# Transformer forward pass: feed-forward blocks around a recurrent-and-attention mixer

A Trainium2 kernel in raw Bass, and a series of changes to it. Each change is traced through the code, then its result is given.

The kernel runs `NB = 3 * depth` blocks; each layer is a feed-forward block, a mixer that joins a gated linear recurrence with causal attention, and a second feed-forward block. Weight tiles stream through a ring of four slots: sync loads `raw`, the scalar engine writes its rounded part `whi`, gpsimd writes the remainder `wlo`, and the tensor engine multiplies both parts against split operands such as `xh` and `xl`. PSUM is divided into four pairs of banks, and outside attention every product or statistic is a numbered unit that takes one pair. The semaphores `lo_ready`, `hi_ready`, `raw_full` and `slots_used` order the ring, and `psum_free` orders the pairs. The scalar and vector engines read the units out, apply norms, gates and softmax, and update the residual `h`, which sync stores at the end.

## The inputs

The reference program's inputs, by name, type and shape:

~~~text
x: float32 [1, 512, 1024]
meta_tokens: float32 [16, 1024]
ffn1_pre_g: float32 [2, 1024]
ffn1_w_gate: float32 [2, 1024, 2816]
ffn1_w_up: float32 [2, 1024, 2816]
ffn1_w_down: float32 [2, 2816, 1024]
ffn1_post_g: float32 [2, 1024]
mix_pre_g: float32 [2, 1024]
w_in: float32 [2, 1024, 1696]
lru_conv_w: float32 [2, 4, 512]
lru_conv_b: float32 [2, 512]
lru_w_a: float32 [2, 8, 64, 64]
lru_b_a: float32 [2, 512]
lru_w_x: float32 [2, 8, 64, 64]
lru_b_x: float32 [2, 512]
lru_lambda: float32 [2, 512]
mla_q_norm_g: float32 [2, 384]
mla_w_uq: float32 [2, 384, 768]
mla_kv_norm_g: float32 [2, 256]
mla_w_ukv: float32 [2, 256, 1024]
lru_out_g: float32 [2, 512]
mla_out_g: float32 [2, 512]
w_out: float32 [2, 1024, 1024]
mix_post_g: float32 [2, 1024]
ffn2_pre_g: float32 [2, 1024]
ffn2_w_gate: float32 [2, 1024, 2816]
ffn2_w_up: float32 [2, 1024, 2816]
ffn2_w_down: float32 [2, 2816, 1024]
ffn2_post_g: float32 [2, 1024]
~~~

## The kernel

This version passes the check below. Parts that the changes do not touch are left out, as marked.

~~~python
from contextlib import ExitStack
import numpy as np
import concourse.bass as bass
from concourse import mybir
F32 = mybir.dt.float32
F32R = mybir.dt.float32r
BF16 = mybir.dt.bfloat16
ALU = mybir.AluOpType
ACT = mybir.ActivationFunctionType
AX = mybir.AxisListType
P = 128
EPS = 1e-6
LRU_C = 8.0
N_META = 16
SEQ = 512
T = N_META + SEQ
HALF = T // 2
D = 1024
DC = D // P
CONV = 4
W = 512
WC = W // P
HEADS = 8
NOPE = 64
ROPE = 32
VD = 64
QL = 384
QC = QL // P
KVL = 256
KVC = KVL // P
ROPE_THETA = 10000.0
RING = 4
MASKED = -1e30
PARAMS = [
# ... lines 35 to 39 left out
PCOL = {}
NPAR = 0
# ... lines 42 to 44 left out
C_ID, C_ONE, C_SEL, C_MASK, C_EPS, C_LNS, NCONST = 0, P, 2 * P, 3 * P, 4 * P, 4 * P + 1, 4 * P + 2
S_XR, S_CQ, S_GATE, S_CKV, S_KR, S_GR, S_V, S_K, S_Q, S_OUT = 0, 4, 7, 8, 10, 11, 15, 16, 17, 21
MIX_TILES = [DC] * 7 + [2 * WC] + [DC] * 7 + [KVC * 4] + [4 * KVC] + [2 * QC] * 4 + [DC] * DC
EXP_TANH_TABLES, LN_EXP_TABLES, SILU_TABLES = 0, 6, 18
WARM_UP = 72
LO_PARTS = 4
ACT_ORDER = {
# ... lines 52 to 58 left out
POOL_ORDER = {0: {(0, 1): (0,), (0, 3): (1,), (0, 6): (2,), (1, 3): (3,)},
              2: {(0, 3): (0,), (0, 5): (1,), (0, 6): (2,), (1, 3): (3,)},
              3: {(0, 1): (0,), (0, 4): (1,), (0, 7): (2,), (1, 3): (3,)}}
def build_program(nc, a, out, depth, d_ff):
    FC = d_ff // P
    FH = FC // 2
    MAXT = max(FH, DC)
    NB = 3 * depth
# ... lines 67 to 72 left out
    NSLOT = len(tiles)
    MIX_UNITS = dict(xr=WC, cq=QC, gate=2 * WC, ckv=KVC, statq=1, kr=1, statkv=1, gr=WC, sel=1,
                     v=3, k=4, qa=HEADS // 2, statl=1, qb=HEADS // 2, tr=WC, out=DC)
    U = {}
    n = 0
    for b in range(NB):
        U[b, "post"] = U[b, "pre"] = n
        n += 1
        parts = MIX_UNITS if b % 3 == 1 else dict(gu=2 * FC, out=DC)
        for name, k in parts.items():
            U[b, name] = n
            n += k
    U[NB, "post"] = n
    PAIR_OF, NTH = {}, {}
    turn, taken = 0, [0] * 4
    for b in range(NB):
        last = U[b + 1, "post"]
        order = list(range(U[b, "post"], last))
        fixed = {}
        if b % 3 == 1:
            ut, uo = U[b, "tr"], U[b, "out"]
            order = order[:ut - order[0]] + [uo, ut, ut + 1, uo + 1, ut + 2, ut + 3] + list(range(uo + 2, last))
            fixed = {uo: 0, uo + 1: 1, ut: 2, ut + 1: 3, ut + 2: 2, ut + 3: 3, uo + 2: 2}
        for u in order + ([last] if b == NB - 1 else []):
            turn = fixed[u] if u in fixed else turn
            PAIR_OF[u], NTH[u] = turn, taken[turn]
            taken[turn] += 1
            turn = (turn + 1) % 4
    def trimmed(b):
        return b >= NB - 2
    def unit_q(b, hd):
        return U[b, "qa"] + hd if hd < HEADS // 2 else U[b, "qb"] + hd - HEADS // 2
    def pair_of(u):
        return PAIR_OF[u]
    def free_for(u):
        return NTH[u] + 1
    def read_out(u):
        return NTH[u] + 2
    def slot_used(n):
        return n + 1 + RING
    def lo_made(n):
        return n + 1 + RING
    split = [3 if b % 3 == 1 else 2 for b in range(NB)]
    def events(b, m, s, lead):
        last = DC - 1 - lead
        per = [last + 1 - lead + (k - lead) for k in split]
        first = DC - split[b]
        if m < first:
            return sum(per[:b]) + m + 1 - lead
        return sum(per[:b]) + first - lead + s * (split[b] - lead) + m - first + 1
    def sq_n(b, m, s=1):
        return events(b, m, s, 0)
    def sum_n(b, m, s=1):
        return events(b, m, s, 1)
    def out_slot(b, m):
        return slot0[b] + (S_OUT + m if b % 3 == 1 else 2 * FC + 2 * m + 1)
    def half_n(b, m):
        return sum(split[:b]) + m - (DC - split[b]) + 1
    def seam_n(b, s, k):
        return 2 * DC * b + DC * s + k + 1
    def hsum_n(b, s, k):
        return 2 * (DC - 1) * b + (DC - 1) * s + k
    with ExitStack() as ctx:
        def sem(name):
            return ctx.enter_context(nc.semaphore(name))
        base = [(nc.sbuf_base + 31) // 32 * 32]
        def sb_at(name, offset, shape, dt):
            return nc.alloc_sbuf_tensor_at(name, shape, dt, offset=offset)
# ... lines 141 to 147 left out
        CH = T * 4
# ... lines 149 to 216 left out
        def kt(hd):
            return kt_of[hd % 2][:, hd // 2, :]
        def qt(hd):
            return qt_of[hd % 2][:, hd // 2, :]
        def f(b, k):
            return f_mix[k // WC][:, k % WC, :] if b % 3 == 1 else f_ffn[:, k, :]
        ps = ctx.enter_context(nc.psum_tensor("ps", [P, 8 * 512], F32))
        def pair(i):
            return ps[:, i * 1024:(i + 1) * 1024]
# ... lines 226 to 230 left out
        def col(name, l, k, p=P):
            c = PCOL[name] + k
            return par[0:p, l, c:c + 1]
        def toks(t2, trim):
            return t2[:, N_META:T] if trim else t2[:, 0:T]
        def span(trim, s):
            return (N_META + s * (SEQ // 2), SEQ // 2) if trim else (s * HALF, HALF)
        def half(t2, trim, s):
            t0, nt = span(trim, s)
            return t2[:, t0:t0 + nt]
        SQUARES = (4, 2)
# ... lines 242 to 248 left out
        def bank(u, trim, s):
            c0 = pair_of(u) * 1024 + s * 512
            return ps[:, c0:c0 + span(trim, s)[1]]
        def halves(t2, trim):
            return toks(t2, trim).rearrange("p (a b) -> p a b", a=2)
        def unit(u, trim):
            return pair(pair_of(u)).rearrange("p (a b) -> p a b", a=2)[:, :, 0:span(trim, 0)[1]]
        def groups(trim):
            return [span(trim, s) + (512 * s,) for s in range(2)]
        consts_in = sem("consts_in")
        par_in = sem("par_in")
        zeros_ready = sem("zeros_ready")
        H_PARTS = ((0, 0, 4), (0, 4, 4), (1, 0, 8))
# ... lines 262 to 344 left out
            def __init__(self, eng, s):
                self.eng, self.s, self.n = eng, s, 0
            def link(self, ins):
                self.n += 1
                ins.then_inc(self.s, 1)
                self.eng.wait_ge(self.s, self.n)
        NQ = 4
        ITEMS = HEADS * NQ
        EARLY = HEADS - 2
        OSQ = 2 * NQ
        def keys_of(i):
            return N_META + i * P
        def copied_by_act(i):
            return i <= 2
        def place(e):
            hd, i = e // NQ, e % NQ
            return 2 * 1024 if i == NQ - 1 else (3 * hd + i) % 4 * 512
        def before(e):
            hd, i = e // NQ, e % NQ
            if i == NQ - 1:
                return e - NQ if hd else None
            n = 3 * hd + i - 4
            return n // 3 * NQ + n % 3 if n >= 0 else None
        def score_cols(e):
            c0, nk = place(e), keys_of(e % NQ + 1)
            if e % NQ < NQ - 1:
                return ps[:, c0:c0 + nk]
            return ps[:, c0:c0 + 1024].rearrange("p (a b) -> p a b", a=2)[:, :, 0:HALF]
        def turned_cols(e):
            return ps[:, place(e):place(e) + (e % NQ + 2) * P]
        def meta_turned(c, n):
            return ps[0:N_META, 3 * 512 + c:3 * 512 + c + n]
        def block_of(j):
            return (0, N_META) if j == 0 else (N_META + (j - 1) * P, P)
        def n_meta_layers(l):
            return l
        block = ctx.enter_context(nc.Block())
        @block.sync
        def _(sp):
            def load(n, src, adv=0):
                sp.wait_ge(lo_ready, n + 1 + adv)
                k = tiles[n] * P
                sp.dma_start(raw[:, n % RING, 0:k], src).then_inc(raw_full[n % RING], 16)
            for b in range(NB):
                l, s0 = b // 3, slot0[b]
                if b % 3 == 1:
                    for n in range(S_OUT):
                        if n < S_GATE:
                            src = a["w_in"][l, n]
                        elif n == S_GATE:
                            src = a["w_gates"][l]
                        elif n < S_V:
                            src = a["w_in"][l, n - 1]
                        elif n == S_V:
                            src = a["w_v"][l]
                        elif n == S_K:
                            src = a["w_k"][l]
                        else:
                            src = a["w_q"][l, n - S_Q]
                        load(s0 + n, src)
                        if n == RING:
                            sp.wait_ge(slots_used, slot_used(s0 - 1))
                            sp.dma_start(ropet[1][:, :], a["rope"][1]).then_inc(rope1_in, 16)
                        if n == S_V:
                            sp.wait_ge(cql_ready, QC * (l + 1))
                            sp.dma_start(ropet[0][:, :], a["rope"][0]).then_inc(rope0_in, 16)
                    with sp.Fori(0, DC // 4) as j:
                        for m in range(4):
                            load(s0 + S_OUT + m, a["w_out"][l, j * 4 + m], j * 4)
                else:
                    name = "ffn1" if b % 3 == 0 else "ffn2"
                    with sp.Fori(0, FC // 2) as j:
                        for m in range(2):
                            load(s0 + 2 * m, a[name + "_gate"][l, j * 2 + m], j * 4)
                            load(s0 + 2 * m + 1, a[name + "_up"][l, j * 2 + m], j * 4)
                    with sp.Fori(0, DC // 2) as j:
                        for m in range(2):
                            for q in range(2):
                                load(s0 + 2 * FC + 2 * m + q, a[name + "_down"][l, j * 2 + m, q], j * 4)
            for s in range(2):
                for k in range(DC):
                    sp.wait_ge(h_ready, seam_n(NB - 1, s, k))
                    sp.dma_start(out[k][:, s * (SEQ // 2):(s + 1) * (SEQ // 2)], half(h[:, k, :], True, s))\
                        .then_inc(out_done, 16)
            sp.wait_ge(out_done, 16 * 2 * DC)
        @block.gpsimd
        def _(pool):
            def lo(n, adv=0):
                pool.wait_ge(hi_ready, n + 1 + adv)
                r, k = n % RING, tiles[n] * P
                for p in range(LO_PARTS):
                    at = slice(p * k // LO_PARTS, (p + 1) * k // LO_PARTS)
                    ins = nc.gpsimd.tensor_tensor(wlo[:, r, at], raw[:, r, at], whi[:, r, at].bitcast(F32),
                                                  ALU.subtract)
                ins.then_inc(lo_ready, 1)
            def lo_run(first, last):
                n = first
                while n < last:
                    k = n
                    while k < last and tiles[k] == tiles[n]:
                        k += 1
                    rounds = (k - n) // RING
                    if rounds > 1:
                        with pool.Fori(0, rounds) as j:
                            for m in range(RING):
                                lo(n + m, j * RING)
                        n += rounds * RING
                    while n < k:
                        lo(n)
                        n += 1
            def seam(b):
                trim = b > 0 and trimmed(b - 1)
                order = POOL_ORDER[split[b - 1] if b else 0]
                for s in range(2):
                    hs = half(tmp[4], trim, s)
                    for k in range(1, DC):
                        for q in order.get((s, k), ()):
                            lo(slot0[b] + q)
                        pool.wait_ge(hsq_ready, seam_n(b, s, k))
                        if k > 1:
                            pool.wait_ge(hsum_ready, hsum_n(b, s, k - 1))
                        nc.gpsimd.tensor_tensor(hs, hs, square_of(k, s, trim), ALU.add)\
                            .then_inc(hsum_ready, 1)
            for b in range(NB):
                seam(b)
                lo_run(slot0[b] + RING, slot0[b + 1] if b + 1 < NB else NSLOT)
        @block.scalar
        def _(act):
            chain = Chain(act, act_chain)
            act.dma_start(par[:, :, :], a["params"]).then_inc(par_in, 16)
            for i, (s, k0, nk) in enumerate(H_PARTS):
                act.dma_start(h[:, k0:k0 + nk, s * HALF:(s + 1) * HALF],
                              a["x"][k0:k0 + nk, :, s * HALF:(s + 1) * HALF].rearrange("k p t -> p k t"))\
                    .then_inc(h_in[i], 16)
                if i == 0:
                    act.dma_start(consts[:, :], a["consts"]).then_inc(consts_in, 16)
            def tables(i):
                act.add_instruction(mybir.InstLoadActFuncSet(name=nc.get_next_instruction_name(),
                                                             act_func_set_id=i, ins=[], outs=[]))
            def hi(n, adv=0):
                if n < NSLOT:
                    r, k = n % RING, tiles[n] * P
                    if n >= RING:
                        act.wait_ge(slots_used, slot_used(n - RING) + adv)
                    act.wait_ge(raw_full[r], 16 * (n // RING + 1) + adv * 4)
                    nc.scalar.activation(whi[:, r, 0:k], raw[:, r, 0:k], ACT.Copy).then_inc(hi_ready, 1)
            def inv_rms(dst, u, n, trim=False, bias=0.0):
                nc.scalar.activation(halves(dst, trim), unit(u, trim), ACT.Ln, scale=1.0 / n,
                                     bias=eps).then_inc(psum_free[pair_of(u)], 1)
                act.wait_ge(psum_free[pair_of(u)], read_out(u))
                return nc.scalar.activation(toks(dst, trim), toks(dst, trim), ACT.Exp, scale=-0.5, bias=bias)
            def rms_ln_half(dst, u, n, trim, s):
                return nc.scalar.activation(half(dst, trim, s), bank(u, trim, s), ACT.Ln, scale=1.0 / n,
                                            bias=eps)
            def operand_half(b, k, s):
                l, trim = b // 3, b > 0 and trimmed(b - 1)
# ... lines 501 to 514 left out
            def rs_pre_half(b, s):
# ... lines 516 to 520 left out
                else:
                    ln.then_inc(psum_free[pair_of(u)], 1)
                    act.wait_ge(psum_free[pair_of(u)], read_out(u))
                nc.scalar.activation(half(rs_in, trim, s), half(rs_in, trim, s), ACT.Exp, scale=-0.5)\
                    .then_inc(rs_pre, 1)
            def post_gain(b, m):
                return col("mix_post_g", b // 3, m) if b % 3 == 1 else half_g[:, b // 3, b % 3 // 2, m:m + 1]
            def output_chunk(b, m):
                trim, u = trimmed(b), U[b, "out"] + m
                act.wait_ge(slots_used, slot_used(out_slot(b, m)))
                if m >= 3:
                    act.wait_ge(sum_ready, sum_n(b, m - 2))
                sq = tmp[4] if m == 0 else tmp[m % 2]
                nc.scalar.activation(halves(sq, trim), unit(u, trim), ACT.Square).then_inc(sq_ready, 1)
                nc.scalar.activation(halves(f(b, m), trim), unit(u, trim), ACT.Copy,
                                     scale=post_gain(b, m)).then_inc(psum_free[pair_of(u)], 1)
            def output_half(b, m, s):
                l, trim, u = b // 3, trimmed(b), U[b, "out"] + m
                if s == 0:
                    act.wait_ge(half_mm, half_n(b, m))
                else:
                    act.wait_ge(slots_used, slot_used(out_slot(b, m)))
                act.wait_ge(sum_ready, sum_n(b, m - 2, s))
                nc.scalar.activation(half(tmp[m % 2], trim, s), bank(u, trim, s), ACT.Square)\
# ... lines 545 to 547 left out
                if s == 1:
                    ins.then_inc(psum_free[pair_of(u)], 1)
            def rs_post_half(b, s):
                u, trim = U[b, "post"], trimmed(b - 1)
                act.wait_ge(stat_post, 2 * (b - 1) + s + 1)
                chain.link(rms_ln_half(tmp[2], u, D, trim, s))
                nc.scalar.activation(bank(u, trim, s), half(tmp[2], trim, s), ACT.Exp, scale=-0.5)\
                    .then_inc(rs_post, 1)
# ... lines 556 to 584 left out
            def ffn(b):
                s0, f0 = slot0[b], (b // 3 * 2 + b % 3 // 2) * FC
                u0, trim = U[b, "gu"], b > 0 and trimmed(b - 1)
                def hidden(m, it=0):
                    adv = it * RING
                    ug = u0 + 2 * m
                    mm = m + 2 * it
                    act.wait_ge(psum_free[pair_of(ug)], read_out(ug) + it)
                    nc.scalar.activation(toks(tmp[2], trim), toks(tmp[0], trim), ACT.Silu).then_inc(silu_ready, 1)
                    hi(s0 + 2 * m + RING, adv)
# ... lines 595 to 610 left out
            def mixer(b):
# ... lines 612 to 620 left out
                for g, dst in enumerate((rg, ig)):
                    for c in range(WC):
# ... lines 623 to 625 left out
                        else:
                            act.wait_ge(slots_used, slot_used(s0 + S_GATE))
                        nc.scalar.activation(halves(dst[:, c, :], False), unit(u, False), ACT.Tanh,
                                             scale=0.5, bias=half_b[:, l, g, c:c + 1])\
                            .then_inc(psum_free[pair_of(u)], 1)
                    hi(s0 + 10 + g)
                for c in range(QC):
                    u = U[b, "cq"] + c
                    act.wait_ge(psum_free[pair_of(u)], read_out(u))
                    nc.scalar.activation(cqh[:, c, :], cq[:, c, :], ACT.Copy,
                                         scale=col("mla_q_norm_g", l, c)).then_inc(cqh_ready, 1)
                for c in range(WC):
                    u = U[b, "gate"] + c
                    A, nA = decay[:, 0, l, c:c + 1], decay[:, 1, l, c:c + 1]
                    act.wait_ge(psum_free[pair_of(u)], read_out(u))
                    nc.scalar.activation(av[:, c, :], rg[:, c, :], ACT.Exp, scale=A, bias=A)\
                        .then_inc(decay_ready, 1)
# ... lines 643 to 663 left out
                for c in range(WC):
                    u = U[b, "gr"] + c
                    act.wait_ge(psum_free[pair_of(u)], read_out(u))
                    nc.scalar.activation(gr[:, c, :], gr[:, c, :], ACT.Gelu_apprx_tanh)\
                        .then_inc(gelu_ready, 1)
                act.wait_ge(sel_mm, l + 1)
                u = U[b, "sel"]
                nc.scalar.activation(halves(tmp[0], False), unit(u, False), ACT.Copy)\
                    .then_inc(psum_free[pair_of(u)], 1)
                for i in range(3):
                    u = U[b, "v"] + i
                    if i < 2:
                        act.wait_ge(v_mm, 2 * l + i + 1)
                    else:
                        act.wait_ge(slots_used, slot_used(s0 + S_V))
                    n = 2 if i < 2 else 1
                    nc.scalar.activation(vt[:, 2 * i:2 * i + n, :],
                                         pair(pair_of(u)).rearrange("p (a b) -> p a b", a=2)[:, 0:n, :],
                                         ACT.Copy).then_inc(psum_free[pair_of(u)], 1)
                hi(s0 + 19)
                for i in range(HEADS // 2):
# ... lines 685 to 687 left out
                    else:
                        act.wait_ge(slots_used, slot_used(s0 + S_K))
                    nc.scalar.activation(halves(kt(2 * i)[0:NOPE], False), unit(u, False)[0:NOPE],
                                         ACT.Copy)
                    nc.scalar.activation(halves(kt(2 * i + 1)[NOPE:P], False), unit(u, False)[NOPE:P],
                                         ACT.Copy).then_inc(psum_free[pair_of(u)], 1)
                for c in range(WC):
                    act.wait_ge(y_ready, WC * l + c + 1)
# ... lines 696 to 765 left out
            def transposed_copy_act(l, e):
                E, i = ITEMS * l + e, e % NQ + 1
                act.wait_ge(t_mm, E + 1)
                if e >= 3:
                    act.wait_ge(pv_mm, E - 2)
                nc.scalar.activation(probT[e % 3][:, 0:(i + 1) * P], turned_cols(e), ACT.Copy).then_inc(t_act, 1)
# ... lines 772 to 779 left out
        def _(dve):
# ... lines 781 to 784 left out
            def sm(i):
                return small[:, i * depth * WC:(i + 1) * depth * WC].rearrange("p (l c) -> p l c", l=depth)
# ... lines 787 to 817 left out
                def scratch(k, s):
                    return tmp[3][:, k % 2 * HALF:k % 2 * HALF + span(trim, s)[1]]
                def step(k, s):
                    if k >= 2 or s == 1:
                        dve.wait_ge(h_ready, seam_n(b - 1, s, k - 2))
                    nc.vector.tensor_tensor(scratch(k, s), half(f(b - 1, k), trim, s),
                                            bank(U[b, "post"], trim, s), ALU.mult).then_inc(step_ready, 1)
                def residual(k, s):
                    dve.wait_ge(step_ready, seam_n(b - 1, s, k))
                    hk = half(h[:, k, :], trim, s)
                    nc.vector.tensor_tensor(hk, hk, scratch(k, s), ALU.add).then_inc(h_ready, 1)
                def operand_lo(k, s):
                    dve.wait_ge(xh_ready, seam_n(b, s, k))
                    nc.vector.scalar_tensor_tensor(half(xl[:, k, :], trim, s), half(h[:, k, :], trim, s),
                                                   col(g, l, k), half(xh[:, k, :], trim, s).bitcast(F32),
                                                   ALU.mult, ALU.subtract).then_inc(xl_ready, 1)
# ... lines 834 to 857 left out
            def output_sum(b):
                for m in range(1, DC - split[b]):
                    add_square(b, m)
                for m in range(DC - split[b], DC - 1):
                    add_square(b, m, 0)
            def ffn(b):
                s0, f0 = slot0[b], (b // 3 * 2 + b % 3 // 2) * FC
                u0, trim = U[b, "gu"], b > 0 and trimmed(b - 1)
                def hidden(m, it=0):
# ... lines 867 to 872 left out
                    nc.vector.tensor_tensor(halves(tmp[1], trim), unit(uu, trim), halves(rs_in, trim),
                                            ALU.mult).then_inc(psum_free[pair_of(uu)], 1)
                    dve.wait_ge(psum_free[pair_of(uu)], read_out(uu) + it)
                    dve.wait_ge(silu_ready, f0 + mm + 1)
                    nc.vector.tensor_tensor(toks(tmp[3], trim), toks(tmp[2], trim), toks(tmp[1], trim),
# ... lines 878 to 891 left out
            def scaled(dst, u, n):
                dve.wait_ge(slots_used, slot_used(n))
                nc.vector.tensor_tensor(halves(dst, False), unit(u, False), halves(rs_in, False),
                                        ALU.mult).then_inc(psum_free[pair_of(u)], 1)
                dve.wait_ge(psum_free[pair_of(u)], read_out(u))
            def mixer(b):
                l, s0 = b // 3, slot0[b]
                dve.wait_ge(rs_pre, 2 * (b + 1))
                dve.wait_ge(slots_used, slot_used(s0))
                nc.vector.memset(xr[:, :, 0:CONV - 1], 0.0)
                for c in range(WC):
# ... lines 903 to 935 left out
                u = U[b, "kr"]
                dve.wait_ge(slots_used, slot_used(s0 + S_KR))
                nc.vector.tensor_tensor(halves(tmp[4][0:kr2], False), unit(u, False)[0:kr2],
                                        halves(tmp[4][0:kr2], False), ALU.mult)\
                    .then_inc(psum_free[pair_of(u)], 1)
                scaled(gr[:, 0, :], U[b, "gr"], s0 + S_GR)
                dve.wait_ge(rs_kv, l + 1)
# ... lines 943 to 966 left out
                u = U[b, "sel"]
                dve.wait_ge(psum_free[pair_of(u)], read_out(u))
                for i, (p0, p1) in enumerate(((NOPE, P), (0, NOPE))):
                    nc.vector.tensor_copy(kt_of[i][p0:p1, :, :],
# ... lines 971 to 978 left out
                def queries(hd):
# ... lines 980 to 982 left out
                    else:
                        dve.wait_ge(slots_used, slot_used(s0 + S_Q + hd // 2))
                    nc.vector.tensor_tensor(halves(qt(hd), False), unit(u, False),
                                            halves(ropet[hd % 2], False), ALU.mult)\
                        .then_inc(psum_free[pair_of(u)], 1)
                for hd in range(HEADS // 2):
                    queries(hd)
# ... lines 990 to 995 left out
                def lru_lo(c):
                    dve.wait_ge(ylh_ready, WC * l + c + 1)
                    nc.vector.scalar_tensor_tensor(yll[:, c, :], xc[:, c, :], col("lru_out_g", l, c),
                                                   ylh[:, c, :].bitcast(F32), ALU.mult,
                                                   ALU.subtract).then_inc(yll_ready, 1)
                for c in range(WC - 1):
                    lru_lo(c)
# ... lines 1003 to 1014 left out
                def meta_copy():
                    dve.wait_ge(s0_exp, m0 + 1)
                    chain.link(nc.vector.tensor_reduce(dn, p0, AX.X, ALU.add))
                    dve.wait_ge(t0_mm, m0 + 1)
                    nc.vector.tensor_copy(probT[2][0:nm, 0:P], meta_turned(0, P)).then_inc(t0_copied, 1)
                    chain.link(nc.vector.reciprocal(dn, dn))
                def meta_outputs():
                    dve.wait_ge(o0_mm, m0 + 1)
                    nc.vector.tensor_tensor(
                        osb0[0:nm, :].rearrange("p (h d) -> p h d", h=HEADS),
                        ps[0:nm, 7 * 512:8 * 512].rearrange("p (h d) -> p h d", h=HEADS),
                        dn.unsqueeze(2).broadcast_to([nm, HEADS, VD]), ALU.mult).then_inc(t0_copied, 1)
                def head_out(hd):
                    H = HEADS * l + hd
# ... lines 1029 to 1031 left out
                    nc.vector.tensor_tensor(
                        osb[:, :, hd * VD:(hd + 1) * VD],
                        pair(3)[:, (hd % 2) * 512:(hd % 2) * 512 + NQ * VD].rearrange("p (i d) -> p i d", i=NQ),
                        rd.unsqueeze(2).broadcast_to([P, NQ, VD]), ALU.mult).then_inc(o_copied, 1)
                if not trimmed(b):
                    meta_maxima()
# ... lines 1038 to 1074 left out
                for c in range(WC):
# ... lines 1076 to 1082 left out
                    nc.vector.scalar_tensor_tensor(xl[:, WC + c, N_META:T], pr[:, 0:SEQ], g,
                                                   xh[:, WC + c, N_META:T].bitcast(F32), ALU.mult,
                                                   ALU.subtract).then_inc(psum_free[pair_of(u)], 1)
                output_sum(b)
            def square_sum(b, name, z, nch, n0, acc, done):
# ... lines 1088 to 1096 left out
                        else:
                            chain.link(ins)
            for b in range(NB):
                seam(b)
                if b % 3 == 1:
                    mixer(b)
                else:
                    ffn(b)
            seam(NB)
        @block.tensor
        def _(pe):
            pe.sem_inc(slots_used, RING)
            pe.sem_inc(lo_ready, RING)
            for i in range(4):
                pe.sem_inc(psum_free[i], 1)
            pe.wait_ge(zeros_ready, 1)
            with pe.Fori(0, WARM_UP // 8):
                for _ in range(8):
                    nc.tensor.matmul(pair(3)[:, 0:P], maskb[:, :], maskb[:, :], start=True, stop=True)
            def mm(o, w, x, start, stop):
                return nc.tensor.matmul(o, w, x, start=start, stop=stop)
            def tile(u, n, t, xhk, xlk, grp, first, last):
                pr, r = pair(pair_of(u)), n % RING
                wh, wl = whi[:, r, t * P:(t + 1) * P], wlo[:, r, t * P:(t + 1) * P]
                for w, x, start, stop in ((wh, xhk, first, False), (wh, xlk, False, False),
                                          (wl, xhk, False, last)):
                    for t0, nt, c0 in grp:
                        ins = mm(pr[:, c0:c0 + nt], w, x[:, t0:t0 + nt], start, stop)
                return ins
            def slot_in(n, adv=0):
                pe.wait_ge(lo_ready, lo_made(n) + adv)
            def unit_free(u, it=0):
                pe.wait_ge(psum_free[pair_of(u)], free_for(u) + it)
            def product(u, n, trim, adv=0, it=0, led=False, leads=False):
                slot_in(n, adv)
                if not led:
                    unit_free(u, it)
                for k in range(DC):
                    if leads and k == DC - 1:
                        unit_free(u + 1, it)
                    ins = tile(u, n, k, xh[:, k, :], xl[:, k, :], groups(trim), k == 0, k == DC - 1)
                ins.then_inc(slots_used, 1)
            def opening(b, u, n, trim):
                first, second = groups(trim)
# ... lines 1141 to 1150 left out
                for k in range(DC - 2):
                    pe.wait_ge(xl_ready, seam_n(b, 1, k))
                    for q in range(3):
                        tile(u + q, n + q, k, xh[:, k, :], xl[:, k, :], [second], k == 0, False)
                for q in range(3):
                    if q == 2:
                        stat_in(b, 1)
                    for k in range(DC - 2, DC):
                        if q == 0:
                            pe.wait_ge(xl_ready, seam_n(b, 1, k))
                        ins = tile(u + q, n + q, k, xh[:, k, :], xl[:, k, :], [second], False, k == DC - 1)
                    ins.then_inc(slots_used, 1)
            def output(b, x, first=0):
                trim, Q = trimmed(b), 1 if b % 3 == 1 else 2
                per = len(x) // Q
                def chunk(m, grp, taking, giving):
                    u = U[b, "out"] + m
                    if taking and (m == first and b % 3 == 1 or not giving):
                        unit_free(u)
                    for k in range(len(x)):
                        n, t = out_slot(b, m) + 1 - Q + k // per, k % per
                        if taking and t == 0:
                            slot_in(n)
                        if taking and m == 0 and b % 3 != 1 and t == 0:
                            pe.wait_ge(hidl_ready, (b // 3 * 2 + b % 3 // 2) * FC + k + per)
                        if m < DC - split[b] - 1 and k == len(x) - 1:
                            unit_free(u + 1)
                        ins = tile(u, n, t, x[k][0], x[k][1], grp, k == 0, k == len(x) - 1)
                        if giving and t == per - 1:
                            ins.then_inc(slots_used, 1)
                        elif not giving and k == len(x) - 1:
                            ins.then_inc(half_mm, 1)
                        if m == DC - split[b] and not taking and k == (FH - 1 if b % 3 != 1 else 2):
                            stat_out(b, 0)
                for m in range(first, DC - split[b]):
                    chunk(m, groups(trim), True, True)
                for s in range(2):
                    for m in range(DC - split[b], DC):
                        chunk(m, groups(trim)[s:s + 1], s == 0, s == 1)
            def partition_sum(u, trim, srcs, s):
                unit_free(u)
                for i, src in enumerate(srcs):
                    for t0, nt, c0 in groups(trim):
                        ins = mm(pair(pair_of(u))[:, c0:c0 + nt], ones, src[:, t0:t0 + nt],
                                 i == 0, i == len(srcs) - 1)
                ins.then_inc(s, 1)
            def half_sum(u, trim, s, srcs, done):
                for i, src in enumerate(srcs):
                    ins = mm(bank(u, trim, s), ones, half(src, trim, s), i == 0, i == len(srcs) - 1)
                ins.then_inc(done, 1)
# ... lines 1201 to 1207 left out
            def stat_out(b, s):
                pe.wait_ge(sum_ready, sum_n(b, DC - 2, s))
                pe.wait_ge(sq_ready, sq_n(b, DC - 1, s))
                if s == 0:
                    unit_free(U[b + 1, "post"])
                half_sum(U[b + 1, "post"], trimmed(b), s, [tmp[4], tmp[(DC - 1) % 2]], stat_post)
# ... lines 1214 to 1222 left out
            def mixer(b):
# ... lines 1224 to 1234 left out
                for g in range(2 * WC):
# ... lines 1236 to 1239 left out
                    ins = tile(u, n, g, xch[:, c, :], xcl[:, c, :], grp, True, True)
                    ins.then_inc(gate_mm if g < 2 * WC - 1 else slots_used, 1)
                for c in range(KVC):
                    product(U[b, "ckv"] + c, s0 + S_CKV + c, False)
# ... lines 1244 to 1252 left out
                ukr = U[b, "kr"]
                pe.wait_ge(psum_free[pair_of(ukr)], read_out(ukr))
                for t0, nt, c0 in grp:
                    ins = mm(pair(pair_of(u))[:, c0:c0 + nt], sel[0:2 * ROPE], tmp[4][0:2 * ROPE, t0:t0 + nt],
# ... lines 1257 to 1262 left out
                for i in range(3):
                    u = U[b, "v"] + i
                    unit_free(u)
                    for q in range(2 if i < 2 else 1):
                        t0 = block_of(2 * i + q)[0]
                        o = pair(pair_of(u))[:, q * 512:(q + 1) * 512]
                        for c in range(KVC):
# ... lines 1270 to 1272 left out
                            ins = mm(o, ckvl[:, c, t0:t0 + P], whi[:, r, wv], False, c == KVC - 1)
                    ins.then_inc(v_mm if i < 2 else slots_used, 1)
                n = s0 + S_K
                slot_in(n)
                for i in range(HEADS // 2):
                    u = U[b, "k"] + i
                    unit_free(u)
                    for c in range(KVC):
                        ins = tile(u, n, KVC * i + c, ckvh[:, c, :], ckvl[:, c, :], grp, c == 0, c == KVC - 1)
                    ins.then_inc(k_mm if i < HEADS // 2 - 1 else slots_used, 1)
                pe.wait_ge(cql_ready, QC * (l + 1))
                for hd in range(HEADS):
# ... lines 1285 to 1287 left out
                    unit_free(u)
                    for c in range(QC):
                        ins = tile(u, n, QC * (hd % 2) + c, cqh[:, c, :], cql[:, c, :], grp,
                                   c == 0, c == QC - 1)
                    ins.then_inc(slots_used if hd % 2 else q_mm, 1)
                    if hd == HEADS // 2 - 1:
                        pe.wait_ge(lsum_ready, 3 * (l + 1))
                        us = U[b, "statl"]
                        partition_sum(us, False, [ig[:, 0, :]], stat_mix)
                attention(b)
                ot = U[b, "tr"]
                n_on = WC * l + n_meta_layers(l) + (0 if trimmed(b) else 1)
                def turn_back(c):
                    u = ot + c
                    if c < 2:
                        pe.wait_ge(o_copied, HEADS * (l + 1))
                    unit_free(u)
                    pe.wait_ge(on_ready, n_on + c + 1)
                    pr = pair(pair_of(u))
                    if not trimmed(b):
                        nc.tensor.transpose(pr[:, 512:512 + N_META], osb0[0:N_META, c * P:(c + 1) * P],
                                            ident[0:N_META, 0:N_META])
                    for i in range(NQ):
                        ins = nc.tensor.transpose(pr[:, i * P:(i + 1) * P], osb[:, i, c * P:(c + 1) * P], ident)
                    ins.then_inc(tr_mm, 1)
                x = [(ylh[:, k, :], yll[:, k, :]) for k in range(WC)] + \
                    [(xh[:, k, :], xl[:, k, :]) for k in range(WC, DC)]
                def out_part(m, k0, k1):
                    u, n = U[b, "out"] + m, out_slot(b, m)
                    if k0 == 0:
                        slot_in(n)
                        unit_free(u)
                    for k in range(k0, k1):
                        if m == 0 and k >= WC:
                            tr = ot + k - WC
                            pe.wait_ge(psum_free[pair_of(tr)], read_out(tr))
                        ins = tile(u, n, k, x[k][0], x[k][1], groups(trimmed(b)), k == 0, k == DC - 1)
                    if k1 == DC:
                        ins.then_inc(slots_used, 1)
                pe.wait_ge(yll_ready, WC * (l + 1))
                out_part(0, 0, WC)
                out_part(1, 0, 2)
                turn_back(0)
                turn_back(1)
                out_part(1, 2, WC)
                turn_back(2)
                turn_back(3)
                out_part(0, WC, DC)
                out_part(1, WC, DC)
                output(b, x, 2)
            def attention(b):
                l = b // 3
                last = U[b, "tr"] - 1
                for u in range(last - 3, last + 1):
                    pe.wait_ge(psum_free[pair_of(u)], read_out(u))
                pe.wait_ge(krope_ready, 2 * (l + 1))
                m0, nm = n_meta_layers(l), N_META
                def meta_scores():
                    for hd in range(HEADS):
                        o = meta_turned(hd * nm, nm)
                        mm(o, qt(hd)[:, 0:nm], kt(hd)[:, 0:nm], True, False)
                        ins = mm(o, identb[0:nm, 0:nm], maskb[0:nm, 0:nm], False, True)
                    ins.then_inc(s0_mm, 1)
# ... lines 1351 to 1356 left out
                def meta_outputs():
                    pe.wait_ge(t0_copied, 2 * m0 + 1)
                    for hd in range(HEADS):
                        ins = mm(ps[0:nm, 7 * 512 + hd * VD:7 * 512 + (hd + 1) * VD],
                                 probT[2][0:nm, hd * nm:(hd + 1) * nm],
                                 vt[0:nm, 0, hd * VD:(hd + 1) * VD], True, True)
                    ins.then_inc(o0_mm, 1)
# ... lines 1364 to 1377 left out
                def copied(e):
                    full, i = ITEMS // 2 * l + e // NQ * 2, e % NQ + 1
                    if copied_by_act(i):
                        pe.wait_ge(t_act, full + i)
                    else:
                        pe.wait_ge(t_dve, full + i - 2)
# ... lines 1384 to 1390 left out
                def outputs(e):
                    hd, i = e // NQ, e % NQ + 1
                    copied(e)
                    if i == 1 and hd >= 2:
                        pe.wait_ge(o_copied, HEADS * l + hd - 1)
                    if e == NQ and not trimmed(b):
                        pe.wait_ge(t0_copied, 2 * m0 + 2)
                    c0 = (hd % 2) * 512 + (i - 1) * VD
                    for j in range(i + 1):
                        kn = block_of(j)[1]
                        ins = mm(pair(3)[:, c0:c0 + VD], probT[e % 3][0:kn, j * P:(j + 1) * P],
                                 vt[0:kn, j, hd * VD:(hd + 1) * VD], j == 0, j == i)
                    ins.then_inc(pv_mm, 1)
                if not trimmed(b):
                    meta_scores()
                for e in range(ITEMS + 3):
                    if e == 2 and not trimmed(b):
                        meta_transposes()
                    if 2 <= e < ITEMS + 2:
                        transposes(e - 2)
                    if e < ITEMS:
                        scores(e)
                    if e == 3 and not trimmed(b):
                        meta_outputs()
                    if e >= 3:
                        outputs(e - 3)
            for b in range(NB):
                if b % 3 == 1:
                    mixer(b)
                else:
                    ffn(b)
            stat_out(NB - 1, 1)
def _feature_columns(v):
    v = v.reshape(v.shape[0], -1, P)
    return v.transpose(0, 2, 1)
def _tiles(w, rows, cols):
    return w.reshape(w.shape[0], rows, P, cols, P).transpose(0, 3, 2, 1, 4).reshape(w.shape[0], cols, P, rows * P)
def _block_diagonal(w):
    L, H, n, _ = w.shape
# ... lines 1430 to 1434 left out
def _swap(w):
    n = ROPE // 2
    return np.concatenate([w[..., n:], w[..., :n]], axis=-1)
# ... lines 1438 to 1456 left out
def kernel(**inputs):
# ... lines 1458 to 1461 left out
    FC = d_ff // P
# ... lines 1463 to 1493 left out
    a = {n[3:]: nc.dram_tensor(n, v.shape, mybir.dt.from_np(v.dtype), kind="ExternalInput").ap()
         for n, v in arrays.items()}
    out = nc.dram_tensor("out_t", (DC, P, SEQ), F32, kind="ExternalOutput").ap()
# ... lines 1497 to 1501 left out
~~~

## The check

Each version is built for the chip and then run in the instruction-level simulator with its race detector on. The run must end, and the outputs must be finite and agree with the reference within bounds. A version can fail by a data race (a PSUM bank conflict among them), a semaphore race, a deadlock, NaN or inf, wrong values, a read of memory that it has not written, or a refusal by the build. The simulator fills memory that was never written with NaN and refuses most reads of bytes that still belong to an earlier tile.

## Change 1, to the kernel above

~~~diff
--- before.py
+++ after.py
@@ -1124,7 +1124,7 @@
                         ins = mm(pr[:, c0:c0 + nt], w, x[:, t0:t0 + nt], start, stop)
                 return ins
             def slot_in(n, adv=0):
-                pe.wait_ge(lo_ready, lo_made(n) + adv)
+                pe.wait_ge(lo_ready, n + 1 + adv)
             def unit_free(u, it=0):
                 pe.wait_ge(psum_free[pair_of(u)], free_for(u) + it)
             def product(u, n, trim, adv=0, it=0, led=False, leads=False):
~~~

The change lowers the count of lo_ready that slot_in waits for on the tensor engine, from lo_made(n) + adv to n + 1 + adv. Two things are to be checked: whether that count, given the RING that pe.sem_inc adds to lo_ready at the start, is reached only after wlo and whi hold tile n, and whether gpsimd's lo cannot rewrite a wlo slot that tile still reads.

`pe.sem_inc(lo_ready, RING)` puts 4 into lo_ready before any matmul, and each `lo` adds 1 through `ins.then_inc(lo_ready, 1)` on its last part. slot_in now passes at n + 1. For n = 0 that is 1, which the seed alone exceeds with no `lo` finished, and tiles 1, 2 and 3 pass the same way. For a later n the count stands for n - 3 finished calls, that is tiles 0 to n - 4, so wlo's slot may still hold tile n - 4.

For the rewriting, `lo(n + 4)` waits for hi_ready at n + 5, and `hi(n + 4)` waits for slots_used at slot_used(n), which is n + 5. Less the seed of 4 that is n + 1 consumed tiles, tile n included. No slot is rewritten by a later tile's `lo` under a tile that reads it.

The first half is broken. In `tile`, the triple `(wl, xhk, False, last)` reads tile 0 from wlo's slot 0, while gpsimd's subtract into that slot may still be running. The wait that should order the read after the write counts only the seed, so the two race on wlo.

Verdict: it fails with a data race.

Result: the version failed with a data race.

~~~text
RaceCondition: Single-core race (core 0)
READ(wlo_55) without proper synchronization with prior op WRITE(wlo_55) which is Pool instruction #6, but this READ is only synchronized with Pool instructions through #4.
Prior Instruction I-683 :  PL TensorTensor wait:S[hi_ready]>=1 out=[dt.float32r@wlo_55_set:[[5632, 128], [1, 256]]] in=[dt.float32@raw_53_set:[[5632, 128], [1, 256]], dt.float32@whi_54_set:[[5632, 128], [1, 256]]] op=AluOpType.subtract 
Current Instruction I-5485 :  PE Matmult out=[dt.float32@ps_set+1024:[[4096, 128], [1, 264]]] in=[dt.float32r@xh_50_set:[[4224, 128], [1, 264]], dt.float32r@wlo_55_set:[[5632, 128], [1, 128]]] start_tensor_calc=False stop_tensor_calc=False tile_size=(128, 128) tile_position=(0, 0) 
~~~

## Change 2, to the kernel above

~~~diff
--- before.py
+++ after.py
@@ -83,31 +83,16 @@
             U[b, name] = n
             n += k
     U[NB, "post"] = n
-    PAIR_OF, NTH = {}, {}
-    turn, taken = 0, [0] * 4
-    for b in range(NB):
-        last = U[b + 1, "post"]
-        order = list(range(U[b, "post"], last))
-        fixed = {}
-        if b % 3 == 1:
-            ut, uo = U[b, "tr"], U[b, "out"]
-            order = order[:ut - order[0]] + [uo, ut, ut + 1, uo + 1, ut + 2, ut + 3] + list(range(uo + 2, last))
-            fixed = {uo: 0, uo + 1: 1, ut: 2, ut + 1: 3, ut + 2: 2, ut + 3: 3, uo + 2: 2}
-        for u in order + ([last] if b == NB - 1 else []):
-            turn = fixed[u] if u in fixed else turn
-            PAIR_OF[u], NTH[u] = turn, taken[turn]
-            taken[turn] += 1
-            turn = (turn + 1) % 4
     def trimmed(b):
         return b >= NB - 2
     def unit_q(b, hd):
         return U[b, "qa"] + hd if hd < HEADS // 2 else U[b, "qb"] + hd - HEADS // 2
     def pair_of(u):
-        return PAIR_OF[u]
+        return u % 4
     def free_for(u):
-        return NTH[u] + 1
+        return u // 4 + 1
     def read_out(u):
-        return NTH[u] + 2
+        return u // 4 + 2
     def slot_used(n):
         return n + 1 + RING
     def lo_made(n):
@@ -1160,12 +1145,12 @@
                             pe.wait_ge(xl_ready, seam_n(b, 1, k))
                         ins = tile(u + q, n + q, k, xh[:, k, :], xl[:, k, :], [second], False, k == DC - 1)
                     ins.then_inc(slots_used, 1)
-            def output(b, x, first=0):
+            def output(b, x):
                 trim, Q = trimmed(b), 1 if b % 3 == 1 else 2
                 per = len(x) // Q
                 def chunk(m, grp, taking, giving):
                     u = U[b, "out"] + m
-                    if taking and (m == first and b % 3 == 1 or not giving):
+                    if taking and (m == 0 and b % 3 == 1 or not giving):
                         unit_free(u)
                     for k in range(len(x)):
                         n, t = out_slot(b, m) + 1 - Q + k // per, k % per
@@ -1175,6 +1160,9 @@
                             pe.wait_ge(hidl_ready, (b // 3 * 2 + b % 3 // 2) * FC + k + per)
                         if m < DC - split[b] - 1 and k == len(x) - 1:
                             unit_free(u + 1)
+                        if m == 0 and b % 3 == 1 and k >= WC:
+                            tr = U[b, "tr"] + k - WC
+                            pe.wait_ge(psum_free[pair_of(tr)], read_out(tr))
                         ins = tile(u, n, t, x[k][0], x[k][1], grp, k == 0, k == len(x) - 1)
                         if giving and t == per - 1:
                             ins.then_inc(slots_used, 1)
@@ -1182,7 +1170,7 @@
                             ins.then_inc(half_mm, 1)
                         if m == DC - split[b] and not taking and k == (FH - 1 if b % 3 != 1 else 2):
                             stat_out(b, 0)
-                for m in range(first, DC - split[b]):
+                for m in range(DC - split[b]):
                     chunk(m, groups(trim), True, True)
                 for s in range(2):
                     for m in range(DC - split[b], DC):
@@ -1297,10 +1285,8 @@
                 attention(b)
                 ot = U[b, "tr"]
                 n_on = WC * l + n_meta_layers(l) + (0 if trimmed(b) else 1)
-                def turn_back(c):
+                for c in range(WC):
                     u = ot + c
-                    if c < 2:
-                        pe.wait_ge(o_copied, HEADS * (l + 1))
                     unit_free(u)
                     pe.wait_ge(on_ready, n_on + c + 1)
                     pr = pair(pair_of(u))
@@ -1310,31 +1296,10 @@
                     for i in range(NQ):
                         ins = nc.tensor.transpose(pr[:, i * P:(i + 1) * P], osb[:, i, c * P:(c + 1) * P], ident)
                     ins.then_inc(tr_mm, 1)
+                pe.wait_ge(yll_ready, WC * (l + 1))
                 x = [(ylh[:, k, :], yll[:, k, :]) for k in range(WC)] + \
                     [(xh[:, k, :], xl[:, k, :]) for k in range(WC, DC)]
-                def out_part(m, k0, k1):
-                    u, n = U[b, "out"] + m, out_slot(b, m)
-                    if k0 == 0:
-                        slot_in(n)
-                        unit_free(u)
-                    for k in range(k0, k1):
-                        if m == 0 and k >= WC:
-                            tr = ot + k - WC
-                            pe.wait_ge(psum_free[pair_of(tr)], read_out(tr))
-                        ins = tile(u, n, k, x[k][0], x[k][1], groups(trimmed(b)), k == 0, k == DC - 1)
-                    if k1 == DC:
-                        ins.then_inc(slots_used, 1)
-                pe.wait_ge(yll_ready, WC * (l + 1))
-                out_part(0, 0, WC)
-                out_part(1, 0, 2)
-                turn_back(0)
-                turn_back(1)
-                out_part(1, 2, WC)
-                turn_back(2)
-                turn_back(3)
-                out_part(0, WC, DC)
-                out_part(1, WC, DC)
-                output(b, x, 2)
+                output(b, x)
             def attention(b):
                 l = b // 3
                 last = U[b, "tr"] - 1
@@ -1414,6 +1379,7 @@
                         meta_outputs()
                     if e >= 3:
                         outputs(e - 3)
+                pe.wait_ge(o_copied, HEADS * (l + 1))
             for b in range(NB):
                 if b % 3 == 1:
                     mixer(b)
~~~

The change replaces the PAIR_OF and NTH tables with u % 4 and u // 4, and runs the transposes, then output, after an o_copied wait that ends attention. Two things are to be checked: whether each pair's psum_free count matches the order in which its units are taken and read, and whether output's first chunk waits for each tr unit before reading xh and xl from WC on.

Units are numbered from 0 in sequence, so u // 4 lower units share pair u % 4. psum_free starts at 1 and gains 1 per unit read, which makes free_for(u) "all earlier tenants read" and read_out(u) one more. The loop over c takes ot to ot + 3. `output` then takes ot + 4 to ot + 11 in order: chunk 0 by `unit_free(u)`, chunks 1 to 4 by `unit_free(u + 1)` at the previous chunk's k = 7, chunks 5 to 7 by the `not giving` branch. Attention uses the pairs outside this numbering. It enters after read_out of four consecutive units, one per pair, and leaves after `copied(e)` for all 32 items and o_copied at 8 * (l + 1), one per head_out.

In chunk 0, k = 4 to 7 wait for read_out(tr) of c = 0 to 3. That increment sits on the vector engine's write of `xl[:, WC + c, N_META:T]`, which takes `xh[:, WC + c, N_META:T]` as an input, so both exist in those columns when it fires. Chunks 1 to 7 come behind these waits on the same engine. In those columns every read of xh and xl from WC on follows its write.

Verdict: it passes the check.

Result: the version passed the check.

## Change 3, on top of change 2

~~~diff
--- before.py
+++ after.py
@@ -94,8 +94,6 @@
     def read_out(u):
         return u // 4 + 2
     def slot_used(n):
-        return n + 1 + RING
-    def lo_made(n):
         return n + 1 + RING
     split = [3 if b % 3 == 1 else 2 for b in range(NB)]
     def events(b, m, s, lead):
@@ -367,7 +365,7 @@
         @block.sync
         def _(sp):
             def load(n, src, adv=0):
-                sp.wait_ge(lo_ready, n + 1 + adv)
+                sp.wait_ge(slots_used, n + 1 + adv)
                 k = tiles[n] * P
                 sp.dma_start(raw[:, n % RING, 0:k], src).then_inc(raw_full[n % RING], 16)
             for b in range(NB):
@@ -388,7 +386,6 @@
                             src = a["w_q"][l, n - S_Q]
                         load(s0 + n, src)
                         if n == RING:
-                            sp.wait_ge(slots_used, slot_used(s0 - 1))
                             sp.dma_start(ropet[1][:, :], a["rope"][1]).then_inc(rope1_in, 16)
                         if n == S_V:
                             sp.wait_ge(cql_ready, QC * (l + 1))
@@ -1109,7 +1106,7 @@
                         ins = mm(pr[:, c0:c0 + nt], w, x[:, t0:t0 + nt], start, stop)
                 return ins
             def slot_in(n, adv=0):
-                pe.wait_ge(lo_ready, lo_made(n) + adv)
+                pe.wait_ge(lo_ready, n + 1 + adv)
             def unit_free(u, it=0):
                 pe.wait_ge(psum_free[pair_of(u)], free_for(u) + it)
             def product(u, n, trim, adv=0, it=0, led=False, leads=False):
~~~

The change makes sync's load wait on slots_used instead of lo_ready, drops the separate wait before the ropet[1] load, and has slot_in wait for lo_ready at n + 1 + adv. Two things are to be checked: whether load's slots_used wait also covers earlier users of ropet[1]'s bytes, and whether slot_in's count, with pe.sem_inc(lo_ready, RING) present, is reached only after wlo holds tile n.

`load(s0 + RING)` now waits for slots_used at s0 + 5. Less the seed of 4, that is s0 + 1 consumed tiles, so tile s0 of the mixer is done and with it tile s0 - 1, the last of the preceding feed-forward block. The Trainium skill's page on TensorE has matmuls finish in program order, so the increment on a tile's last matmul covers its earlier reads. The ropet[1] load stands behind this wait on sync, one tile later than the dropped line's s0 + 4. Its bytes are free.

`pe.sem_inc(lo_ready, RING)` still adds 4, and slot_in passes at n + 1. `slot_in(0)` asks for 1 and finds 4 before gpsimd has finished any `lo`. In general the count proves only n - 3 calls, up to tile n - 4.

So in `tile` the triple with `wl` reads tile 0 from wlo's slot 0 with nothing in that count placing it after the subtract in `lo(0)`: a data race on wlo. The early consumption would also let `load` overwrite raw before `lo` has read it, but that needs a fifth tile, and the read of tile 0 comes first.

Verdict: it fails with a data race.

Result: the version failed with a data race.

~~~text
RaceCondition: Single-core race (core 0)
READ(wlo_55) without proper synchronization with prior op WRITE(wlo_55) which is Pool instruction #6, but this READ is only synchronized with Pool instructions through #4.
Prior Instruction I-681 :  PL TensorTensor wait:S[hi_ready]>=1 out=[dt.float32r@wlo_55_set:[[5632, 128], [1, 256]]] in=[dt.float32@raw_53_set:[[5632, 128], [1, 256]], dt.float32@whi_54_set:[[5632, 128], [1, 256]]] op=AluOpType.subtract 
Current Instruction I-5475 :  PE Matmult out=[dt.float32@ps_set+1024:[[4096, 128], [1, 264]]] in=[dt.float32r@xh_50_set:[[4224, 128], [1, 264]], dt.float32r@wlo_55_set:[[5632, 128], [1, 128]]] start_tensor_calc=False stop_tensor_calc=False tile_size=(128, 128) tile_position=(0, 0) 
~~~

## Change 4, on top of change 2

~~~diff
--- before.py
+++ after.py
@@ -94,8 +94,6 @@
     def read_out(u):
         return u // 4 + 2
     def slot_used(n):
-        return n + 1 + RING
-    def lo_made(n):
         return n + 1 + RING
     split = [3 if b % 3 == 1 else 2 for b in range(NB)]
     def events(b, m, s, lead):
@@ -367,7 +365,7 @@
         @block.sync
         def _(sp):
             def load(n, src, adv=0):
-                sp.wait_ge(lo_ready, n + 1 + adv)
+                sp.wait_ge(slots_used, n + 1 + adv)
                 k = tiles[n] * P
                 sp.dma_start(raw[:, n % RING, 0:k], src).then_inc(raw_full[n % RING], 16)
             for b in range(NB):
@@ -388,7 +386,6 @@
                             src = a["w_q"][l, n - S_Q]
                         load(s0 + n, src)
                         if n == RING:
-                            sp.wait_ge(slots_used, slot_used(s0 - 1))
                             sp.dma_start(ropet[1][:, :], a["rope"][1]).then_inc(rope1_in, 16)
                         if n == S_V:
                             sp.wait_ge(cql_ready, QC * (l + 1))
@@ -469,8 +466,6 @@
             def hi(n, adv=0):
                 if n < NSLOT:
                     r, k = n % RING, tiles[n] * P
-                    if n >= RING:
-                        act.wait_ge(slots_used, slot_used(n - RING) + adv)
                     act.wait_ge(raw_full[r], 16 * (n // RING + 1) + adv * 4)
                     nc.scalar.activation(whi[:, r, 0:k], raw[:, r, 0:k], ACT.Copy).then_inc(hi_ready, 1)
             def inv_rms(dst, u, n, trim=False, bias=0.0):
@@ -1091,7 +1086,6 @@
         @block.tensor
         def _(pe):
             pe.sem_inc(slots_used, RING)
-            pe.sem_inc(lo_ready, RING)
             for i in range(4):
                 pe.sem_inc(psum_free[i], 1)
             pe.wait_ge(zeros_ready, 1)
@@ -1109,7 +1103,7 @@
                         ins = mm(pr[:, c0:c0 + nt], w, x[:, t0:t0 + nt], start, stop)
                 return ins
             def slot_in(n, adv=0):
-                pe.wait_ge(lo_ready, lo_made(n) + adv)
+                pe.wait_ge(lo_ready, n + 1 + adv)
             def unit_free(u, it=0):
                 pe.wait_ge(psum_free[pair_of(u)], free_for(u) + it)
             def product(u, n, trim, adv=0, it=0, led=False, leads=False):
@@ -1145,12 +1139,12 @@
                             pe.wait_ge(xl_ready, seam_n(b, 1, k))
                         ins = tile(u + q, n + q, k, xh[:, k, :], xl[:, k, :], [second], False, k == DC - 1)
                     ins.then_inc(slots_used, 1)
-            def output(b, x):
+            def output(b, x, first=0):
                 trim, Q = trimmed(b), 1 if b % 3 == 1 else 2
                 per = len(x) // Q
                 def chunk(m, grp, taking, giving):
                     u = U[b, "out"] + m
-                    if taking and (m == 0 and b % 3 == 1 or not giving):
+                    if taking and (m == first and b % 3 == 1 or not giving):
                         unit_free(u)
                     for k in range(len(x)):
                         n, t = out_slot(b, m) + 1 - Q + k // per, k % per
~~~

The change makes load wait on slots_used, removes hi's slots_used wait, the lo_ready seed and the ropet[1] wait, lowers slot_in's count, and gives output a first parameter. Two things are to be checked: whether raw_full alone keeps hi from overwriting a whi slot that the tensor engine still reads, and whether load's slots_used wait orders the ropet[1] load after earlier users of its bytes.

`hi(n)` waits for raw_full[n % 4] at 16 * (n // 4 + 1), which only `load(n)` completes. `load(n)` is issued after slots_used reaches n + 1: the seed of 4 plus n - 3 tiles, tile n - 4 included. So whi's slot has been read when `hi(n)` writes it, and `lo(n)` follows through hi_ready at n + 1. slot_in asks for n + 1 of an unseeded lo_ready, hence for `lo(n)` itself. Tile n - 4 consumed thus implies `lo(n - 4)` finished with raw, and `load(n)` may overwrite it. The Trainium skill's DMA page warns of two DMAs in flight on one semaphore; here the next load into a slot starts only after the previous one was converted and consumed, so 16 more means landed data.

`load(s0 + RING)` waits for s0 + 5, so tile s0 is consumed and every tile of the block before it. The ropet[1] load behind it starts one tile later than the dropped wait at s0 + 4 required.

`first` defaults to 0 and `output(b, x)` leaves it there, so `m == first` is the old `m == 0`. Every ring reuse stays ordered.

Verdict: it passes the check.

Result: the version passed the check.
